# A change to a kernel

A Trainium2 kernel in raw Bass. Each change is traced through the code before it is run; then its result is given, and at the end why.

## The inputs

From the reference program:

~~~python
D_MODEL = 1024
BATCH = 1
SEQ = 256
DEPTH = 1
D_FF = 2816
A_HEADS = 8
A_HEAD_DIM = 64
A_WIDTH = A_HEADS * A_HEAD_DIM
MOBA_BLOCK = 256
MOBA_TOPK = 3
Q_CHUNK = 64
G_GROUPS = 8
G_CHUNK = 128
G_WIDTH = 512
G_GROUP_DIM = G_WIDTH // G_GROUPS
IN_WIDTH = 3 * A_WIDTH + 2 * G_WIDTH
N_BRANCHES = 2
EPS = 1e-6
N_META = 16
NORM_EPS = 1e-6
HG_HEADS = 8
HG_DK = D_MODEL // HG_HEADS
HG_DV = D_MODEL // HG_HEADS
HG_WIDTH = HG_HEADS * HG_DK
HG_CHUNK = 16
MLA_HEADS = 8
QK_NOPE = 128
QK_ROPE = 64
V_HEAD = 128
Q_LORA = 256
KV_LORA = 256
ROPE_THETA = 10000.0
ATTN_BLOCK = 128
FFN_HIDDEN = ((8 * D_MODEL + 3 * 256 - 1) // (3 * 256)) * 256
IN_SIZES = (HG_WIDTH, HG_WIDTH, HG_WIDTH, HG_WIDTH,
            Q_LORA, KV_LORA, QK_ROPE,
            D_MODEL, D_MODEL)
IN_COLS = sum(IN_SIZES)
_drawn_inputs = setup_inputs
def setup_inputs(seed=0):
    out = dict(first_inputs(seed))
    for name, value in second_inputs(seed + 1).items():
        if name != "x":
            out[name + "_2"] = value
    return out
def setup_inputs(seed=0):
    import zlib
    import numpy as np
    out = dict(_drawn_inputs(seed))
    spreads = {}
    factors = {'gmlp_ln_g': 6.617,
     'gmlp_ln_b': 8.0,
     'b_gate': 8.0,
     'b_gate_2': 8.0,
     'lb_logits_2': 16.969,
     'hg_norm_g_2': 26.184,
     'q_a_norm_g_2': 8.0,
     'kv_a_norm_g_2': 8.0,
     'mix_post_g_2': 3.463,
     'ffn_pre_g_2': 3.474,
     'ffn_post_g_2': 16.215}
    for name, (base, spread) in spreads.items():
        noise = np.random.default_rng([zlib.crc32(name.encode()), seed]).standard_normal(out[name].shape)
        drawn = base * np.exp(spread * noise) if base else spread * noise
        out[name] = __import__('jax').numpy.asarray(drawn.astype(out[name].dtype))
    for name, factor in factors.items():
        out[name] = (out[name] * factor).astype(out[name].dtype)
    return out
~~~

## The kernel

This version passes the check below. Parts that the changes do not touch are left out, as marked.

~~~python
from contextlib import ExitStack
import numpy as np
import concourse.bass as bass
from concourse import mybir
F32 = mybir.dt.float32
F32R = mybir.dt.float32r
ALU = mybir.AluOpType
ACT = mybir.ActivationFunctionType
AX_X = mybir.AxisListType.X
P = 128
D = 1024
DC = D // P
SEQ = 256
META = 16
L2 = SEQ + META
# ... lines 16 to 20 left out
NT = SEQ // P
EPS = 1e-6
AH, AD = 8, 64
AW = AH * AD
GG, GC, GW = 8, 128, 512
GD = GW // GG
# ... lines 27 to 48 left out
T_MASK, T_COS, T_SIN, T_LVL = 0, L2, 2 * L2, 3 * L2
# ... lines 50 to 58 left out
    row = np.arange(P)
# ... lines 60 to 64 left out
        for half in range(2 if h else 0):
# ... lines 66 to 88 left out
def program(nc, a, vec_d, id_d, tab_d, out):
    ctx = ExitStack()
    with ctx:
# ... lines 92 to 97 left out
        ps = ctx.enter_context(nc.psum_tensor("ps", [P, 8, 512], F32))
# ... lines 99 to 105 left out
        a_hi = sb("a_hi", [P, DC, SEQ], F32R)
        a_lo = sb("a_lo", [P, DC, SEQ], F32R)
# ... lines 108 to 111 left out
        ident = sb("ident", [P, P], F32)
# ... lines 113 to 124 left out
        mask = tab[:, T_MASK:T_MASK + L2]
# ... lines 126 to 131 left out
        def view(at, *dims):
            n = int(np.prod(dims))
            v = ar[:, at:at + n]
            if len(dims) == 1:
                return v
            names = "abcd"[:len(dims)]
            return v.rearrange("p (" + " ".join(names) + ") -> p " + " ".join(names),
                               **dict(zip(names, dims)))
# ... lines 140 to 146 stand in the diff
            return (x_hi[:, :, 0:SEQ], x_lo[:, :, 0:SEQ]) if f == 0 else (a_hi[:], a_lo[:])
        def first_rows(c):
            return ps[:, 4 + c // 2, SEQ * (c % 2):SEQ * (c % 2) + SEQ]
        def hidden_part(f, part, J):
            if J == PAIRS * f:
                return strided((a_hi, a_lo)[part][:] if f == 0 else (x_hi, x_lo)[part], (1040, 272, 272)[f], [(304, 368, 320)[f], 2], [1, SEQ])
# ... lines 153 to 155 left out
            return (a_hi, a_lo)[part][:, c:c + 2, :] if f == 0 else (x_hi, x_lo)[part][:, 4 + c:6 + c, 0:SEQ]
        def pair(v):
            return v.rearrange("p (c t) -> p c t", c=2)
        qT, kT = view(2048, 4, SEQ), view(3072, 4, SEQ)
        V1 = view(4096, NT, AW)
        uT = view(5120, 4, SEQ)
        vg = view(6144, NT, GW)
        gates = view(7168, 16, SEQ)
        S1 = view(11264, 4, 384)
        pT1 = view(12800, 4, 384)
        wsT = view(15360, GG, GC)
        gbias = view(16384, 4, GC)
        ln_g, ln_b = view(14336, GW), view(14848, GW)
        tA, tB = view(0, 1024), view(1024, 1024)
        tC, tD = view(11264, 1024), view(12288, 1024)
        meta = sb("meta", [P, 2, DC, META], F32)
        out_tok = view(2048, NT, D)
        q2, k2, f2 = view(0, HH, SEQ), view(2048, HH, L2), view(4224, HH, L2)
        gA = view(4224, DC, SEQ)
        Am = view(4224, 2, SEQ)
        cq, ckv, q_sw = view(4224, 2, SEQ), view(4736, 2, L2), view(5280, 4, SEQ)
        qn, hiT, hgs = view(6400, HH, SEQ), view(6400, HH, L2), view(6400, HH, SEQ)
        kn, yb = view(8576, HH, L2), view(8576, DC, SEQ)
        V2, V2m = view(10752, NT, D), view(12800, D)
        V2h = view(16896, 2, P)
        kmix = view(12800, HH, P)
        AT = view(13824, HH, 3, P)
        q_pe, k_pe, k_sw = view(13824, 4, SEQ), view(14848, L2), view(15120, L2)
        S2 = view(15120, 2, P + META + L2)
        pT2, pT2m = view(15952, 2, 384), view(16896, SEQ)
        mT = view(13824, 2, 512)
        mg = view(0, DC, SEQ)
        yp, pgb = view(4096, 4, 512), view(6144, D)
        K0 = P + META
# ... lines 190 to 192 left out
        def kick(at, width=SEQ):
            return [strided(v[:], at, [1, width]) for v in (a_hi, a_lo)]
# ... lines 195 to 206 left out
        def token_means():
            return ps[:, 4, SEQ:SEQ + 4].rearrange("p (i two) -> p i two", two=2)[:, :, 0]
# ... lines 209 to 226 left out
        def up(n, it, per=6):
# ... lines 228 to 237 left out
        def mixer1_act(act, split_hi, input_hi):
            n = N_MIX1
            def exps(g):
                act.wait_ge(s["s1_biased"], g + 1)
                for t in range(NT):
                    for o in range(4):
                        v = S1[:, o, P:] if t else S1[:, o, 0:P]
# ... lines 245 to 247 left out
            def copy_probs(g):
                for o in range(4):
                    act.wait_ge(s["p1_T"], 4 * g + o + 1)
# ... lines 251 to 257 stand in the diff
                    for half in range(2):
                        act.wait_ge(s["merged1b"], half + 1)
                        nc.scalar.activation(x_hi[:, 4 + 2 * half:6 + 2 * half, 0:SEQ], pair(tC[:, 512 * half:512 * half + 512]),
                                             ACT.Copy).then_inc(s["m_hi"], 1)
                if i == 25:
                    input_hi(a_hi, vec[:, VEC["ffn2_norm"]:], 8, [3])
# ... lines 264 to 267 left out
                if 22 <= i < 25:
                    input_hi(a_hi, vec[:, VEC["ffn2_norm"]:], 8, [i - 22])
# ... lines 270 to 277 left out
                if i == 10:
# ... lines 279 to 284 left out
                    nc.scalar.activation(small[:, 58:60], small[:, 49:57:4], ACT.Sqrt, bias=eps[:]).then_inc(s["std_ready"], 1)
# ... lines 286 to 291 left out
                if i == 15:
                    act.wait_ge(s["gm_ready"], 1)
                    act.wait_ge(s["kick_read"], 1)
                    nc.scalar.activation(a_hi[:, 4:8, :], tA.rearrange("p (c t) -> p c t", c=4), ACT.Copy).then_inc(s["gm_hi"], 1)
# ... lines 296 to 299 left out
                        nc.scalar.activation(gates[:, c, :], gates[:, c, :], ACT.Sigmoid,
                                             bias=vec[:, VEC["b_gate"] + c:VEC["b_gate"] + c + 1]).then_inc(s["gsig_done"], 1)
        def mixer1_dve(dve, split_lo, seq, input_lo, residual, inverse):
# ... lines 303 to 310 stand in the diff
                seq(nc.vector.reciprocal(lb[:, 3, :], lb[:, 3, :]))
                seq(nc.vector.tensor_tensor(lb[:, 4, :], lb[:, 1, :], lb[:, 3, :], ALU.mult))
# ... lines 313 to 322 stand in the diff
                seq(nc.vector.tensor_tensor(meta[:, 0], meta[:, 0], gp, ALU.mult))
                nc.vector.tensor_copy(x_hi[:, :, SEQ:L2], meta[:, 0]).then_inc(s["meta_hi"], 1)
                dve.wait_ge(s["meta_hi"], 1)
                nc.vector.tensor_tensor(x_lo[:, :, SEQ:L2], meta[:, 0], x_hi[:, :, SEQ:L2].bitcast(F32),
                                        ALU.subtract).then_inc(s["meta_lo"], 1)
            def group_scores(g):
# ... lines 329 to 343 stand in the diff
            def group_probs(g):
                dve.wait_ge(s["exp1_done"], 8 * (g + 1))
                seq(nc.vector.reciprocal(small[:, 24:32], small[:, 16:24]))
                r0 = small[:, 24:28].unsqueeze(2).to_broadcast([P, 4, P])
                r1 = small[:, 28:32].unsqueeze(2).to_broadcast([P, 4, SEQ])
                nc.vector.tensor_tensor(S1[:, :, 0:P], S1[:, :, 0:P], r0, ALU.mult).then_inc(s["p1_ready"], 1)
# ... lines 350 to 356 stand in the diff
                dve.wait_ge(s["gelu_done"], 2)
                for t in range(NT):
                    st, mv = small[:, 32 + 8 * t:38 + 8 * t], small[:, 48 + 4 * t:50 + 4 * t]
                    seq(nc.vector.bn_stats(st, vg[:, t, :]))
                    nc.vector.bn_aggr(mv, st).then_inc(s["ln_stats"], 1)
            def layer_norm_apply():
                dve.wait_ge(s["std_ready"], 4)
                nc.vector.reciprocal(small[:, 60:62], small[:, 58:60]).then_inc(s["rstd_ready"], 1)
                dve.wait_ge(s["rstd_ready"], 4)
                for t in range(NT):
# ... lines 367 to 371 left out
                nc.vector.tensor_tensor(x_lo[:, c0:c1, 0:SEQ], src.rearrange("p (c t) -> p c t", t=SEQ), x_hi[:, c0:c1, 0:SEQ].bitcast(F32),
                                        ALU.subtract).then_inc(s["m_lo"], 1)
            def spatial_gate():
# ... lines 375 to 381 stand in the diff
            dve.wait_ge(s["tab_loaded"], 16)
            inverse(2)
            inverse(3, rcol[:, 1, 0:2], rcol[:, 0, 0:2])
            dve.wait_ge(s["rstd_ready"], 3)
            for i in range(26):
                if i != 21:
                    dve.wait_ge(s["slab_used"], n + i + 1)
                if i < 4:
                    dst = (qT, kT)[i // 2][:, 2 * (i % 2):2 * (i % 2) + 2, :]
                    nc.vector.tensor_tensor(dst, acc(i), bc2, ALU.mult).then_inc(s["evac"], 1)
                elif i < 6 or i in (8, 9):
                    dst, j = (V1, i - 4) if i < 6 else (vg, i - 8)
                    for t in range(NT):
# ... lines 395 to 398 left out
                    nc.vector.tensor_tensor(uT[:, 2 * (i - 6):2 * (i - 5), :], acc(i), bc2, ALU.mult).then_inc(s["evac"], 1)
                elif i < 18:
                    nc.vector.tensor_tensor(gates[:, 2 * (i - 10):2 * (i - 9), :], acc(i), bc2, ALU.mult).then_inc(s["evac"], 1)
                elif i < 22:
# ... lines 403 to 407 left out
                        nc.vector.tensor_tensor((tA, tB, tC)[i - 18], y, gt, ALU.mult).then_inc(s["evac"], 1)
                    if i == 19:
                        dve.wait_ge(s["evac"], 20)
                        nc.vector.tensor_tensor(tA, tA, tB, ALU.add).then_inc(s["merged1"], 1)
# ... lines 412 to 414 left out
                    if i == 21:
                        dve.wait_ge(s["evac"], 21)
                        for half in range(2):
# ... lines 418 to 428 left out
                            nc.vector.tensor_tensor(tC[:, v], tC[:, v], tD[:, v], ALU.add).then_inc(s["merged1b"], 1)
# ... lines 430 to 460 left out
                if i == 15:
                    spatial_gate()
                    dve.wait_ge(s["gm_hi"], 1)
                    nc.vector.tensor_tensor(a_lo[:, 4:8, :], tA.rearrange("p (c t) -> p c t", c=4),
                                            a_hi[:, 4:8, :].bitcast(F32), ALU.subtract).then_inc(s["gm_lo"], 1)
        def mixer2_act(act, split_hi, load_table):
# ... lines 467 to 482 left out
            for i in range(2, 43):
                if i in (36, 37):
                    split_hi(n + i + 3)
                if 35 <= i < 39:
                    j = i - 35
                    act.wait_ge(s["merged2"], j + 1)
                    nc.scalar.activation(x_hi[:, 2 * j:2 * j + 2, 0:SEQ], pair(mT[:, j % 2, :]), ACT.Copy).then_inc(s["m2_hi"], 1)
# ... lines 490 to 517 left out
                if i == 7:
                    act.wait_ge(s["xhi_done"], 25)
                    nc.scalar.activation(kick(1552)[0], x_hi[:, 0, 0:SEQ].bitcast(F32), ACT.Copy).then_inc(s["kick_hi"], 1)
# ... lines 521 to 525 left out
                if i == 3:
                    act.wait_ge(s["cmean_mm"], 1)
                    for dst, src in ((r_q, ps[:, 2, 0:SEQ]), (r_kv, ps[:, 3, 0:L2]),
                                     (rcol[:, 0, 2:5], ps[:, 6, 0:6].rearrange("p (t two) -> p t two", two=2)[:, :, 0])):
                        nc.scalar.activation(dst, src, ACT.Sqrt, scale=float(D // QL), bias=eps[:]).then_inc(s["cstd_ready"], 1)
# ... lines 531 to 562 left out
                if i == 26:
                    act.wait_ge(s["slab_used"], n + i + 1)
                    nc.scalar.activation(kick(1296)[0], x_hi[:, 0, 0:SEQ].bitcast(F32), ACT.Copy).then_inc(s["kick_hi"], 1)
# ... lines 566 to 598 left out
                if i == 31:
                    for b in range(2):
                        act.wait_ge(s["o_final"], b + 1)
                        if b:
                            act.wait_ge(s["kick_read"], 2)
                        nc.scalar.activation(a_hi[:, 4 * b:4 * b + 4, :], q2[:, 4 * b:4 * b + 4, :], ACT.Copy).then_inc(s["o_hi"], 1)
# ... lines 605 to 608 left out
        def mixer2_dve(dve, split_lo, seq, inverse, input_lo):
# ... lines 610 to 622 left out
                nc.vector.tensor_tensor(turned(dst[:, :, m + P:]), src[:, :, P:SEQ], bc(r[:, m + P:], 2), ALU.mult).then_inc(s["evac"], 1)
            def pair_scores(p):
# ... lines 625 to 630 left out
                for t, (v, src, m, _) in enumerate(parts):
                    nc.vector.scalar_tensor_tensor(out=v, in0=src, scalar=MLA_SCALE, in1=m, op0=ALU.mult, op1=ALU.add).then_inc(s["s2_masked"], 1)
# ... lines 633 to 637 left out
                for t, (v, _, _, nk) in enumerate(parts):
# ... lines 639 to 641 left out
                    nc.vector.tensor_tensor(v, v, r.unsqueeze(2).to_broadcast([P, 2, nk]), ALU.mult).then_inc(s["p2_ready"], 1)
# ... lines 643 to 648 left out
            def forget(j):
# ... lines 650 to 652 left out
                nc.vector.tensor_scalar(k2[:, 2 * j:2 * j + 2, :], f2[:, 2 * j:2 * j + 2, :], -1.0, 1.0, ALU.mult,
                                        ALU.add).then_inc(s["f_ready"], 1)
            def level(l):
# ... lines 656 to 659 left out
                else:
# ... lines 661 to 666 left out
                    for half, (lo, hi) in enumerate(ranges):
                        o, f = blocks(k2, lo, hi)[:, :, :, half, :], blocks(f2, lo, hi)[:, :, :, 1 - half, 0:1]
                        nc.vector.tensor_tensor(o, o, f.to_broadcast(list(o.shape)), ALU.mult).then_inc(s["k_scaled"], 1)
# ... lines 670 to 674 left out
                    if l == len(LEVELS) - 1:
                        dve.wait_ge(s["f_total"], l)
                        tot = f2[:, :, X0:X0 + 1].to_broadcast([P, HH, META])
                        nc.vector.tensor_tensor(meta[:, 0], k2[:, :, 0:META], tot, ALU.mult).then_inc(s["hg_ready"], 1)
# ... lines 679 to 702 left out
                nc.vector.tensor_tensor(dst[:, :, w - SEQ:], acc(j, SEQ), bc(R2[:, X0:], 2), ALU.mult).then_inc(s["evac"], 1)
            for j, (_, _, sqs, _, _, _, o) in enumerate(latent):
                dve.wait_ge(s["csq_done"], j + 1)
                nc.vector.tensor_tensor(o, sqs[:, 0, :], sqs[:, 1, :], ALU.add).then_inc(s["css_ready"], 1)
# ... lines 707 to 714 left out
            for i in range(2, 43):
# ... lines 716 to 719 left out
                    nc.vector.tensor_tensor(k_pe[:, X0:], ps[:, 7, 0:SEQ], R2[:, X0:], ALU.mult).then_inc(s["evac"], 1)
# ... lines 721 to 723 left out
                elif i in (5, 6):
# ... lines 725 to 728 left out
                    nc.vector.tensor_tensor(q_pe[:, 2 * j:2 * j + 2, :], pair(ps[:, 12 - i, :]), bc(r_q, 2), ALU.mult).then_inc(s["evac"], 1)
                elif i in (7, 8):
# ... lines 731 to 738 left out
                    if i == 7:
                        dve.wait_ge(s["xlo_done"], 25)
                        nc.vector.tensor_copy(kick(1552)[1], x_lo[:, 0, 0:SEQ].bitcast(F32)).then_inc(s["kick_lo"], 1)
# ... lines 742 to 746 left out
                    nc.vector.tensor_tensor(kn[:, 4 * j:4 * j + 2, :], ps[:, k:k + 2, 0:L2], bc(r_kv, 2), ALU.mult).then_inc(s["evac"], 1)
# ... lines 748 to 752 left out
                    nc.vector.tensor_tensor(gB[:, 2 * j:2 * j + 2, :], acc(i, SEQ), bc(R2[:, X0:], 2), ALU.mult).then_inc(s["evac"], 1)
# ... lines 754 to 759 left out
                    nc.vector.tensor_tensor(yb[:, 2 * j:2 * j + 2, :], acc(i, SEQ), gB[:, 2 * j:2 * j + 2, :], ALU.mult).then_inc(s["evac"], 1)
                elif 27 <= i < 31:
# ... lines 762 to 764 left out
                    nc.vector.tensor_tensor(hgs[:, 2 * j:2 * j + 2, :], acc(i, SEQ), bc(R2[:, X0:], 2), ALU.mult).then_inc(s["evac"], 1)
                    if j == 0:
                        nc.vector.tensor_copy(kick(1296)[1], x_lo[:, 0, 0:SEQ].bitcast(F32)).then_inc(s["kick_lo"], 1)
                elif 31 <= i < 35:
                    j = i - 31
                    nc.vector.tensor_tensor(gA[:, 2 * j:2 * j + 2, :], acc(i, SEQ), bc(R2[:, X0:], 2), ALU.mult).then_inc(s["evac"], 1)
                elif 35 <= i < 39:
# ... lines 772 to 776 left out
                    nc.vector.tensor_tensor(m, acc(i, SEQ), gA[:, 2 * j:2 * j + 2, :], ALU.mult).then_inc(s["evac"], 1)
                    dve.wait_ge(s["evac"], E2 + i + 1)
                    nc.vector.tensor_tensor(m, m, yb[:, 2 * j:2 * j + 2, :], ALU.add).then_inc(s["merged2"], 1)
# ... lines 780 to 825 left out
                if i == 31:
                    for b in range(2):
                        dve.wait_ge(s["o_hi"], b + 1)
                        nc.vector.tensor_tensor(a_lo[:, 4 * b:4 * b + 4, :], q2[:, 4 * b:4 * b + 4, :],
                                                a_hi[:, 4 * b:4 * b + 4, :].bitcast(F32), ALU.subtract).then_inc(s["o_lo"], 1)
# ... lines 831 to 835 left out
            for b in range(4):
                v, hb = mg[:, 2 * b:2 * b + 2, :], h[:, 2 * b:2 * b + 2, :]
                if b == 0:
                    for c in range(2):
                        nc.vector.tensor_tensor(mg[:, c, :], mg[:, c, :], r, ALU.mult).then_inc(s["mg_scaled"], 1)
                        dve.wait_ge(s["mg_scaled"], c + 1)
                        nc.vector.tensor_tensor(h[:, c, :], h[:, c, :], mg[:, c, :], ALU.add).then_inc(s[("h_first", "h_new")[c]], 1)
# ... lines 843 to 848 left out
                nc.vector.tensor_tensor(hb, hb, v, ALU.add).then_inc(s["h_new"], 1)
                if b > 1:
                    input_lo(b - 1, g, 32, (a_hi, a_lo))
            input_lo(3, g, 32, (a_hi, a_lo))
# ... lines 853 to 855 left out
        def _(sp):
            xs = a["x"][0].rearrange("(i p) d -> p i d", p=P)
            w0 = a["ffn1_w_gate"][0].rearrange("(k p) c -> p k c", p=P)[:, :, 0:256]
            for half in range(2):
                c, k = slice(512 * half, 512 * half + 512), slice(4 * half, 4 * half + 4)
                sp.dma_start(x_tok[:, :, c], xs[:, :, c]).then_inc(s[f"x_loaded{half}"], 16)
                done = slab_in[0] if half else s["slab0_in"]
                sp.dma_start(wview(stage, 0, DC)[:, k, :], w0[:, k, :]).then_inc(done, 16)
            def load(n, src, dst=None, it=None):
                if n >= RING or it is not None:
                    sp.wait_ge(s["lo_ready"], up(max(n - RING + 1, 1), it))
                if dst is None:
                    dst = wview(stage, n, src.shape[1])
                sp.dma_start(dst, src).then_inc(slab_in[n % RING], 16)
# ... lines 870 to 873 left out
            def ffn_loads(f, wg, g0, wu, u0, wd):
# ... lines 875 to 877 left out
                with sp.Fori(0, (PAIRS - 1) // 2) as it:
# ... lines 879 to 883 left out
            def first_ffn_loads(wg, wu, wd):
                for c in range(2):
                    dst = wview(stage, 1, DC)[:, :, P * c:P * c + P]
                    sp.dma_start(dst, cols(wu, P * c, P)).then_inc(slab_in[1] if c else s["slab1_in"], 16)
                load(2, cols(wg, 256))
                for J in range(1, PAIRS):
                    if J > 1:
                        load(3 * J - 1, cols(wg, 256 * J))
                    load(3 * J, cols(wu, 256 * J))
# ... lines 893 to 899 stand in the diff
            first_ffn_loads(a["ffn1_w_gate"][0], a["ffn1_w_up"][0], a["ffn1_w_down"][0])
            n = N_MIX1
            for i in range(10):
# ... lines 903 to 914 left out
            gb0 = ga0 + D
# ... lines 916 to 931 left out
            for i in range(NT):
                for b in range(2):
                    c = slice(512 * b, 512 * b + 512)
                    sp.wait_ge(s["out_copied"], 2 * i + b + 1)
                    sp.dma_start(out[0, P * i:P * (i + 1), c], out_tok[:, i, c]).then_inc(s["store_done"], 16)
            sp.wait_ge(s["store_done"], 2 * 16 * NT)
        @block.gpsimd
        def _(pool):
# ... lines 940 to 959 left out
            nc.gpsimd.memset(ones[:], 1.0 / D).then_inc(s["ones_ready"], 1)
            sum_squares(ssx, sq, "sq_done", 0, DC - 4, "ss_first")
            pool.wait_ge(s["ws_loaded"], 16)
            nc.gpsimd.affine_select(out=ws, in_=ws, compare_op=ALU.is_ge, fill=0.0, base=0,
                                    pattern=[[0, GG], [-1, GC]], channel_multiplier=1).then_inc(s["ws_masked"], 1)
# ... lines 965 to 967 left out
            pool.wait_ge(s["ws_T"], 1)
# ... lines 969 to 976 left out
            nc.gpsimd.tensor_tensor(vg, vg, ln_b.unsqueeze(1).to_broadcast([P, NT, GW]), ALU.add).then_inc(s["vln_ready"], 1)
# ... lines 978 to 985 left out
            for part, (v, sw, cos, sin) in enumerate(((k_pe, k_sw, tab[:, T_COS:T_COS + L2], tab[:, T_SIN:T_SIN + L2]),
# ... lines 987 to 996 left out
                nc.gpsimd.tensor_tensor(v, v, sw, ALU.add).then_inc(s["rope_done"], 1)
# ... lines 998 to 1024 left out
        def _(act):
# ... lines 1026 to 1029 left out
            act.dma_start(ident[:], id_d).then_inc(s["id_loaded"], 16)
# ... lines 1031 to 1058 left out
            def root(mean, src, dst=std[:, 0, X0:], loaded=False):
# ... lines 1060 to 1062 left out
                nc.scalar.activation(dst, src, ACT.Sqrt, bias=eps[:]).then_inc(s["std_ready"], 1)
            def ffn(f, lookahead=True):
# ... lines 1065 to 1068 left out
                def hidden_hi(J, m, it=None):
# ... lines 1070 to 1072 left out
                    nc.scalar.activation(hidden_part(f, 0, J), pair(hid), ACT.Copy).then_inc(s["hid_hi_done"], 1)
# ... lines 1074 to 1118 left out
            def first_squares(b):
                act.wait_ge(s["xlo_done"], 2 * b + 2)
                nc.scalar.activation(sq[:, 2 * b:2 * b + 2, :], pair(ps[:, 4 + b, :]), ACT.Square).then_inc(s["sq_done"], 1)
# ... lines 1122 to 1147 left out
            nc.scalar.activation(kick(1296)[0], x_hi[:, 0, 0:SEQ].bitcast(F32), ACT.Copy).then_inc(s["kick_hi"], 1)
# ... lines 1149 to 1160 left out
            nc.scalar.activation(std[:, 1, 0:META], ps[:, 5, 0:META], ACT.Sqrt, bias=eps[:]).then_inc(s["std_ready"], 1)
# ... lines 1162 to 1165 left out
            for c in range(2):
                act.wait_ge(s[("h_first", "h_new")[c]], (1, 17)[c])
                nc.scalar.activation(a_hi[:, c, :], h[:, c, :], ACT.Copy, scale=g[:, c:c + 1]).then_inc(s["xhi_done"], 1)
# ... lines 1169 to 1178 left out
            for b in range(4):
# ... lines 1180 to 1185 left out
                if b % 2:
                    i = b // 2
                    act.wait_ge(s["ysum_done"], i + 1)
                    nc.scalar.activation(rcol[:, 0, i:i + 1], small[:, 40 + i:41 + i], ACT.Sqrt, scale=1.0 / D, bias=eps[:]).then_inc(s["y_std"], 1)
        @block.vector
        def _(dve):
# ... lines 1192 to 1218 left out
            def inverse(k, dst=rstd[:, 0, X0:], src=std[:, 0, X0:]):
                dve.wait_ge(s["std_ready"], k)
# ... lines 1221 to 1288 left out
            def residual(b, scale, y=None):
                hb = h[:, 2 * b:2 * b + 2, :]
                nc.vector.scalar_tensor_tensor(out=hb, in0=pair(ps[:, 4 + b, :]) if y is None else y, scalar=scale, in1=hb,
                                               op0=ALU.mult, op1=ALU.add).then_inc(s["h_new"], 1)
            def add_squares2(b):
# ... lines 1294 to 1301 left out
                if b == 3:
                    dve.wait_ge(s["ss_ready"], 4)
                    nc.vector.scalar_tensor_tensor(out=ss2, in0=ss[:, 0, X0:], scalar=EPS, in1=ss2,
                                                   op0=ALU.mult, op1=ALU.add).then_inc(s["ss2_ready"], 1)
# ... lines 1306 to 1353 left out
            nc.vector.tensor_tensor(ss[:, 0, X0:], ss[:, 0, X0:], ss[:, 1, X0:], ALU.add).then_inc(s["ss_ready"], 1)
# ... lines 1355 to 1371 left out
            nc.vector.tensor_copy(kick(1296)[1], x_lo[:, 0, 0:SEQ].bitcast(F32)).then_inc(s["kick_lo"], 1)
# ... lines 1373 to 1379 left out
            for i in range(NT):
                for b in range(2):
                    j = 2 * i + b
                    dve.wait_ge(s["ysq_done"], j + 1)
                    if b:
                        nc.vector.tensor_tensor(small[:, 40 + i:41 + i], small[:, 31 + j:32 + j], small[:, 32 + j:33 + j],
                                                ALU.add).then_inc(s["ysum_done"], 1)
# ... lines 1387 to 1391 left out
                for b in range(2):
# ... lines 1393 to 1395 left out
                    nc.vector.scalar_tensor_tensor(out=o, in0=yp[:, j, :], scalar=rcol[:, 1, i:i + 1], in1=o,
                                                   op0=ALU.mult, op1=ALU.add).then_inc(s["out_copied"], 1)
        @block.tensor
        def _(pe):
# ... lines 1400 to 1405 left out
            def feature_slab(n, outs, src=(x_hi[:, :, 0:SEQ], x_lo[:, :, 0:SEQ]), it=None, parts_base=None, parts="xlo_done", counts=range(1, DC + 1), first_done=None, one_bank=False, kick=None, kick_read=False):
                if n == 0:
                    pe.wait_ge(s["lo0_ready"], 1)
                else:
                    slab_ready(n, it)
                wh, wl = wview(w_hi, n, DC), wview(w_lo, n, DC)
                if parts_base is not None:
                    for k in range(DC):
                        if n == 0 and k in (2, 4):
                            pe.wait_ge(s["lo0_ready"], k // 2 + 1)
                        if n == 0 and k == 6:
                            slab_ready(n)
                        pe.wait_ge(s[parts], parts_base + counts[k])
                        for c in range(2):
                            last = products(outs[c], wh[:, k, P * c:P * c + P], wl[:, k, P * c:P * c + P],
                                            src[0][:, k, :], src[1][:, k, :], k == 0, k == DC - 1, skip=True)
                    last.then_inc(s["slab_used"], 1)
                    return
                if kick is not None:
                    for c in range(2):
                        last = products(outs[c], wh[:, 0, P * c:P * c + P], wl[:, 0, P * c:P * c + P], kick[0], kick[1], c == 0 or not one_bank, False, skip=True)
                    if kick_read:
                        last.then_inc(s["kick_read"], 1)
                    for c in range(2):
                        for k in range(1, DC):
                            last = products(outs[c], wh[:, k, P * c:P * c + P], wl[:, k, P * c:P * c + P],
                                            src[0][:, k, :], src[1][:, k, :], False, k == DC - 1, skip=True)
                    last.then_inc(s["slab_used"], 1)
                    return
                for c in range(2):
                    for k in range(DC):
                        last = products(outs[c], wh[:, k, P * c:P * c + P], wl[:, k, P * c:P * c + P],
                                        src[0][:, k, :], src[1][:, k, :], k == 0, k == DC - 1)
                    if first_done is not None and c == 0:
                        last.then_inc(s[first_done], 1)
                last.then_inc(s["slab_used"], 1)
# ... lines 1442 to 1497 left out
            def halves(bank):
                return [ps[:, bank, 0:SEQ], ps[:, bank, SEQ:2 * SEQ]]
# ... lines 1500 to 1525 left out
            def ffn(f, base, norm, rec):
                n, J0 = N_FFN[f], PAIRS * f
                def gate(J, m, it=None, first=False):
# ... lines 1529 to 1532 left out
                    outs = [ps[:, 2, 0:SEQ], ps[:, 3, 0:SEQ]] if first else halves(J % 2)
# ... lines 1534 to 1542 left out
                if f == 0:
                    gate(J0, n, first=True)
                    second_slab(halves(0), ffn_input(f), lambda: late_mean(norm, "sq_done", ps[:, 7, 0:SEQ]))
# ... lines 1546 to 1548 left out
                for b in range(2):
                    J = J0 + 1 + b
                    gate(J, n + 2 + 3 * b)
                    upward(J, n + 3 + 3 * b)
                    if f == 0 and b == 0:
                        pe.wait_ge(s["h_new"], 4)
                        pe.wait_ge(s["std_ready"], rec)
                    down_slab(f, n + 4 + 3 * b, J - 1, first=b == 0)
                with pe.Fori(0, (PAIRS - 3) // 2) as it:
                    for b in range(2):
                        J = J0 + 3 + b
# ... lines 1560 to 1566 left out
            def token_slab(n, outs):
                slab_ready(n)
                wh, wl = wview(w_hi, n, DC), wview(w_lo, n, DC)
                for t in range(NT):
                    t0 = P * t
                    for k in range(DC):
                        last = products(outs[t], x_hi[:, k, t0:t0 + P], x_lo[:, k, t0:t0 + P], wh[:, k, :], wl[:, k, :],
                                        k == 0, k == DC - 1)
                last.then_inc(s["slab_used"], 1)
            def branch_slab(n, c0, banks, nk=4, parts=None):
                slab_ready(n)
                wh, wl = wview(w_hi, n, nk), wview(w_lo, n, nk)
                for c in range(4):
                    o = ps[:, banks + c // 2, SEQ * (c % 2):SEQ * (c % 2) + SEQ]
                    for k in range(nk):
                        last = products(o, wh[:, k, P * c:P * c + P], wl[:, k, P * c:P * c + P],
                                        a_hi[:, c0 + k, :], a_lo[:, c0 + k, :], k == 0, k == nk - 1)
# ... lines 1584 to 1586 left out
            def mixer1():
                n = N_MIX1
                def scores(g):
# ... lines 1590 to 1614 stand in the diff
                        for j in range(3):
                            last = nc.tensor.transpose(ps[:, 4 + o, P * j:P * j + P], S1[:, o, P * j:P * j + P], ident[:])
                        last.then_inc(s["p1_T"], 1)
                def attend(g):
                    pe.wait_ge(s["p1_copied"], 4 * g + 4)
                    for c2 in range(2):
# ... lines 1621 to 1627 stand in the diff
                def spatial():
                    pe.wait_ge(s["vln_ready"], 3)
# ... lines 1630 to 1658 stand in the diff
                        if i == 19:
                            pe.wait_ge(s["gm_lo"], 1)
                        branch_slab(n + i, 4 * (i % 2), k)
# ... lines 1662 to 1669 stand in the diff
                        pe.wait_ge(s["meta_T_copied"], 1)
                        scores(0)
                    if i == 8:
# ... lines 1673 to 1686 stand in the diff
                xs, xf = (x_hi[:, :, 0:SEQ], x_lo[:, :, 0:SEQ]), (x_hi, x_lo)
                def one_chunk_slab(n, o):
                    slab_ready(n)
# ... lines 1690 to 1693 left out
                def q_slab(n, banks, rope_bank):
                    slab_ready(n)
                    wh, wl = wview(w_hi, n, 2, 768), wview(w_lo, n, 2, 768)
                    for j in range(4):
                        o = ps[:, banks + j // 2, SEQ * (j % 2):SEQ * (j % 2) + SEQ]
                        for k in range(2):
                            c = NOPE * j
                            products(o, wh[:, k, c:c + NOPE], wl[:, k, c:c + NOPE], a_hi[:, k, :], a_lo[:, k, :], k == 0, k == 1)
                    for j in range(2):
                        for k in range(2):
                            c = 4 * NOPE + 2 * ROPE * j
                            last = products(ps[:, rope_bank, SEQ * j:SEQ * j + SEQ], wh[:, k, c:c + P], wl[:, k, c:c + P], a_hi[:, k, :], a_lo[:, k, :], k == 0, k == 1)
                    last.then_inc(s["slab_used"], 1)
                def kv_slab(n, banks, spare, i):
                    slab_ready(n)
                    wh, wl = wview(w_hi, n, 2), wview(w_lo, n, 2)
                    ch, cl = kv_part(a_hi), kv_part(a_lo)
# ... lines 1711 to 1729 left out
                def scores(p):
                    for hh in range(2):
                        hd = 2 * p + hh
                        nc.tensor.matmul(ps[:, 5 + hh, 0:K0], qn[:, hd, 0:P], kn[:, hd, 0:K0], start=True, stop=False, skip_group_check=True)
                        nc.tensor.matmul(ps[:, 5 + hh, K0:K0 + L2], qn[:, hd, P:], kn[:, hd, :], start=False, stop=False, skip_group_check=True)
                    for c, t, nk in ((0, 0, K0), (K0, P, L2)):
                        for hh in range(2):
                            r = ROPE * hh
                            last = nc.tensor.matmul(ps[:, 5 + hh, c:c + nk], q_pe[r:r + ROPE, p, t:t + P], k_pe[r:r + ROPE, 0:nk],
                                                    start=False, stop=True, skip_group_check=True)
                    last.then_inc(s["s2_mm"], 1)
# ... lines 1741 to 1838 left out
                for i in range(2, 43):
                    if i == 3:
                        pe.wait_ge(s["std_ready"], 7)
# ... lines 1842 to 1863 left out
                    elif i < 39:
# ... lines 1865 to 1876 left out
                        feature_slab(n + i, [ps[:, k, 0:SEQ], ps[:, k + 1, 0:SEQ]], src,
                                     kick=kick(1552) if i == 9 else kick(1296) if i in (28, 31, 32) else None, kick_read=i == 32)
# ... lines 1879 to 1945 left out
            nc.tensor.transpose(ps[:, 0, 0:NVEC], vrows[0:NVEC, :], ident[0:NVEC, 0:NVEC]).then_inc(s["vec_T"], 1)
# ... lines 1947 to 1991 left out
~~~

## The check

Each version is built for the chip and then run in the instruction-level simulator with its race detector on. The run must end, and the outputs must be finite and agree with the reference within bounds. A version can fail by a data race, a semaphore race, a deadlock, NaN or inf, wrong values, a read of memory that it has not written, or a refusal by the build. The simulator fills memory that was never written with NaN and refuses most reads of bytes that still belong to an earlier tile.

## Change 1, to the kernel above

~~~diff
--- before.py
+++ after.py
@@ -140,7 +140,7 @@
         x_tok = view(0, NT, D)
         vrows = view(2048, P)
         ws = view(14336, GG, GC)
-        meta_tok = view(7168, D)
+        meta_tok = view(7168, P)
         ga_s, ga_a = view(0, 512), view(512, 512)
         up_s, hid = view(1024, 512), view(1536, 512)
         def ffn_input(f):
@@ -251,7 +251,7 @@
                     nc.scalar.copy(pT1[:, o, :], ps[:, 4 + o, 0:384]).then_inc(s["p1_copied"], 1)
             def attn_hi(g):
                 act.wait_ge(s["pv1_mm"], g + 1)
-                nc.scalar.activation(a_hi[:, 2 * g:2 * g + 2, :].rearrange("p c t -> p (c t)"), ps[:, 4, :],
+                nc.scalar.activation(a_hi[:, 2 * g:2 * g + 2, :].rearrange("p c t -> p (c t)"), ps[:, 7, :],
                                      ACT.Copy).then_inc(s["attn_hi"], 1)
             for i in range(26):
                 if i == 21:
@@ -303,8 +303,8 @@
             n = N_MIX1
             bc2 = rstd[:, 0, X0:].unsqueeze(1).to_broadcast([P, 2, SEQ])
             def acc(i):
-                k = 6 if i == 2 else 2 * (i % 2)
-                return ps[:, k:k + 2, 0:SEQ]
+                k = 2 * (i % 2)
+                return pair(ps[:, 6, :]) if i == 2 else ps[:, k:k + 2, 0:SEQ]
             def forget_bounds():
                 dve.wait_ge(s["lb_exp"], 1)
                 seq(nc.vector.tensor_tensor(lb[:, 3, :], lb[:, 1, :], lb[:, 2, :], ALU.add))
@@ -313,10 +313,10 @@
                 seq(nc.vector.tensor_scalar(lb[:, 5, :], lb[:, 4, :], -1.0, 1.0, ALU.mult, ALU.add))
             def spatial_weights_and_meta():
                 dve.wait_ge(s["ws_T"], 1)
-                nc.vector.tensor_copy(wsT.rearrange("p g i -> p (g i)"), ps[:, 6:8, :].rearrange("p b i -> p (b i)")).then_inc(s["ws_T_copied"], 1)
-                dve.wait_ge(s["meta_T"], 1)
+                nc.vector.tensor_copy(wsT.rearrange("p (two g) i -> p two (g i)", two=2), ps[:, 5:8:2, :]).then_inc(s["ws_T_copied"], 1)
+                dve.wait_ge(s["std_ready"], 3)
                 gp = vec[:, VEC["mix_pre_g_2"]:VEC["mix_pre_g_2"] + DC].unsqueeze(2).to_broadcast([P, DC, META])
-                nc.vector.tensor_copy(meta[:, 0], ps[:, 5, 0:P].rearrange("p (c t) -> p c t", c=DC)).then_inc(s["meta_T_copied"], 1)
+                nc.vector.tensor_copy(meta[:, 0], ps[:, 4, 3 * P:].rearrange("p (c t) -> p c t", c=DC)).then_inc(s["meta_T_copied"], 1)
                 dve.wait_ge(s["meta_T_copied"], 1)
                 seq(nc.vector.tensor_tensor(meta[:, 1], meta[:, 0], meta[:, 0], ALU.mult))
                 nc.vector.tensor_reduce(ss[:, 1, 0:META], meta[:, 1].rearrange("p c t -> p t c"), AX_X, ALU.add)
@@ -329,15 +329,13 @@
                 dve.wait_ge(s["s1_mm"], g + 1)
                 if g:
                     dve.wait_ge(s["p1_T"], 4)
-                m0 = mask[:, L2 - P:].unsqueeze(1).to_broadcast([P, 2, P])
+                m0 = mask[:, L2 - P:].unsqueeze(1).to_broadcast([P, 4, P])
                 m1 = mask[:, L2 - SEQ:].unsqueeze(1).to_broadcast([P, 4, SEQ])
-                for b in range(2):
-                    nc.vector.scalar_tensor_tensor(out=S1[:, 2 * b:2 * b + 2, 0:P],
-                                                   in0=ps[:, 6 + b, 0:SEQ].rearrange("p (h k) -> p h k", h=2),
-                                                   scalar=AD ** -0.5, in1=m0, op0=ALU.mult, op1=ALU.add).then_inc(s["s1_masked"], 1)
+                nc.vector.scalar_tensor_tensor(out=S1[:, :, 0:P], in0=ps[:, 6, :].rearrange("p (h k) -> p h k", h=4),
+                                               scalar=AD ** -0.5, in1=m0, op0=ALU.mult, op1=ALU.add).then_inc(s["s1_masked"], 1)
                 nc.vector.scalar_tensor_tensor(out=S1[:, :, P:], in0=ps[:, 4:6, :].rearrange("p b (h k) -> p (b h) k", h=2),
                                                scalar=AD ** -0.5, in1=m1, op0=ALU.mult, op1=ALU.add).then_inc(s["s1_masked"], 1)
-                dve.wait_ge(s["s1_masked"], 3 * g + 3)
+                dve.wait_ge(s["s1_masked"], 2 * g + 2)
                 nc.vector.reduce_max(small[:, 0:4], S1[:, :, 0:P], AX_X)
                 seq(nc.vector.reduce_max(small[:, 4:8], S1[:, :, P:], AX_X))
                 nc.vector.tensor_scalar(small[:, 8:16], small[:, 0:8], -1.0, None, ALU.mult).then_inc(s["s1_biased"], 1)
@@ -350,7 +348,7 @@
                 nc.vector.tensor_tensor(S1[:, :, P:], S1[:, :, P:], r1, ALU.mult).then_inc(s["p1_ready"], 1)
             def attn_lo(g):
                 dve.wait_ge(s["attn_hi"], g + 1)
-                nc.vector.tensor_tensor(a_lo[:, 2 * g:2 * g + 2, :].rearrange("p c t -> p (c t)"), ps[:, 4, :],
+                nc.vector.tensor_tensor(a_lo[:, 2 * g:2 * g + 2, :].rearrange("p c t -> p (c t)"), ps[:, 7, :],
                                         a_hi[:, 2 * g:2 * g + 2, :].rearrange("p c t -> p (c t)").bitcast(F32),
                                         ALU.subtract).then_inc(s["attn_lo"], 1)
             def layer_norm():
@@ -375,7 +373,7 @@
                 dve.wait_ge(s["mixed_mm"], 1)
                 dve.wait_ge(s["gelu_done"], 3)
                 t4 = tA.rearrange("p (c i t) -> p c i t", c=4, i=NT)
-                mixed = ps[:, 5:7, :].rearrange("p b (c i t) -> p (b c) i t", c=2, i=NT)
+                mixed = ps[:, 4:6, :].rearrange("p b (c i t) -> p (b c) i t", c=2, i=NT)
                 gb = gbias.unsqueeze(2).to_broadcast([P, 4, NT, P])
                 seq(nc.vector.tensor_tensor(t4, mixed, gb, ALU.add))
                 nc.vector.tensor_tensor(tA, tA, uT.rearrange("p c t -> p (c t)"), ALU.mult).then_inc(s["gm_ready"], 1)
@@ -893,7 +891,8 @@
                     load(3 * J + 1, rows(wd, 256 * (J - 1)))
                     if J == 3:
                         sp.dma_start(ws, a["gmlp_w_s"][0].rearrange("g i j -> i g j")).then_inc(s["ws_loaded"], 16)
-                        sp.dma_start(meta_tok[0:META, :], a["meta_tokens_2"]).then_inc(s["meta_loaded"], 16)
+                        for c in range(DC):
+                            sp.dma_start(meta_tok[META * c:META * c + META, :], a["meta_tokens_2"][:, P * c:P * c + P]).then_inc(s["meta_loaded"], 16)
                 last_rows(0, wd)
             def last_rows(n, wd):
                 load(n + FFN_SLABS - 1, rows(wd, 256 * (PAIRS - 1)))
@@ -1590,25 +1589,11 @@
                     pe.wait_ge(s["evac"], 4)
                     for c2 in range(2):
                         c = 2 * g + c2
-                        for half in range(2):
+                        for half, t in ((0, 0), (1, 1), (0, 1), (1, 0)):
                             r = AD * half
-                            nc.tensor.matmul(ps[:, 6 + half, P * c2:P * c2 + P], qT[r:r + AD, c, 0:P],
-                                             kT[r:r + AD, c, 0:P], start=True, stop=True)
-                        for half in range(2):
-                            r = AD * half
-                            last = nc.tensor.matmul(ps[:, 4 + half, SEQ * c2:SEQ * c2 + SEQ], qT[r:r + AD, c, P:],
-                                                    kT[r:r + AD, c, :], start=True, stop=True)
+                            o = ps[:, 4 + half, SEQ * c2:SEQ * c2 + SEQ] if t else ps[:, 6, SEQ * half + P * c2:SEQ * half + P * c2 + P]
+                            last = nc.tensor.matmul(o, qT[r:r + AD, c, P * t:P * t + P], kT[r:r + AD, c, 0:P * t + P], start=True, stop=True)
                     last.then_inc(s["s1_mm"], 1)
-                def spatial_weights_and_meta():
-                    pe.wait_ge(s["evac"], 3)
-                    pe.wait_ge(s["ws_masked"], 1)
-                    for g in range(GG):
-                        last = nc.tensor.transpose(ps[:, 6 + g // 4, P * (g % 4):P * (g % 4) + P], ws[:, g, :], ident[:])
-                    last.then_inc(s["ws_T"], 1)
-                    pe.wait_ge(s["meta_loaded"], 16)
-                    for c in range(DC):
-                        last = nc.tensor.transpose(ps[:, 5, META * c:META * c + META], meta_tok[0:META, P * c:P * c + P], ident[0:META, 0:META])
-                    last.then_inc(s["meta_T"], 1)
                 def turn_probs(g):
                     pe.wait_ge(s["p1_ready"], 2 * g + 2)
                     for o in range(4):
@@ -1621,7 +1606,7 @@
                         for t in range(NT):
                             for half in range(2):
                                 v, o = AD * (4 * g + 2 * c2 + half), 2 * half + c2
-                                out_ = ps[AD * half:AD * half + AD, 4, SEQ * c2 + P * t:SEQ * c2 + SEQ]
+                                out_ = ps[AD * half:AD * half + AD, 7, SEQ * c2 + P * t:SEQ * c2 + SEQ]
                                 probs = pT1[:, o, SEQ:] if t else pT1[:, o, 0:SEQ]
                                 last = nc.tensor.matmul(out_, V1[:, t, v:v + AD], probs, start=t == 0, stop=t == 1)
                     last.then_inc(s["pv1_mm"], 1)
@@ -1630,29 +1615,35 @@
                     for g in range(GG):
                         for t in range(NT):
                             c = g // 2
-                            o = ps[GD * (g % 2):GD * (g % 2) + GD, 5 + c // 2, SEQ * (c % 2) + P * t:SEQ * (c % 2) + P * t + P]
+                            o = ps[GD * (g % 2):GD * (g % 2) + GD, 4 + c // 2, SEQ * (c % 2) + P * t:SEQ * (c % 2) + P * t + P]
                             last = nc.tensor.matmul(o, vg[:, t, GD * g:GD * g + GD], wsT[:, g, :], start=True, stop=True)
                     last.then_inc(s["mixed_mm"], 1)
                 def mean():
+                    pe.wait_ge(s["meta_loaded"], 16 * DC)
+                    nc.tensor.transpose(ps[:, 4, 3 * P:], meta_tok, ident[:])
                     mean_mm(2, ps[:, 4, 0:SEQ])
                     for t in range(NT):
                         last = nc.tensor.matmul(ps[:, 4, SEQ + 2 * t:SEQ + 2 * t + 2], ss[:, 0, X0 + P * t:X0 + P * t + P],
                                                 ones[:, 0:2], start=True, stop=True)
                     last.then_inc(s["mean_done"], 1)
+                    pe.wait_ge(s["ws_masked"], 1)
+                    for g in range(GG):
+                        last = nc.tensor.transpose(ps[:, 5 + g // 4 * 2, P * (g % 4):P * (g % 4) + P], ws[:, g, :], ident[:])
+                    last.then_inc(s["ws_T"], 1)
                 x = (x_hi[:, :, 0:SEQ], x_lo[:, :, 0:SEQ])
                 first_slabs(n, [[ps[:, b, 0:SEQ] for b in (0, 1)], [ps[:, b, 0:SEQ] for b in (2, 3)]], [x, x], 8, mean)
                 for i in range(2, 26):
                     if 3 <= i < 22:
                         pe.wait_ge(s["evac"], i - 1)
-                    k = 6 if i == 2 else 2 * (i % 2)
-                    outs = [ps[:, k, 0:SEQ], ps[:, k + 1, 0:SEQ]]
+                    k = 2 * (i % 2)
+                    outs = halves(6) if i == 2 else [ps[:, k, 0:SEQ], ps[:, k + 1, 0:SEQ]]
                     if i in (4, 5, 8, 9):
                         token_slab(n + i, outs)
                     elif i < 18:
                         if i == 2:
                             pe.wait_ge(s["kick_hi"], 1)
                             pe.wait_ge(s["kick_lo"], 1)
-                        feature_slab(n + i, outs, kick=kick(1296) if i in (2, 6, 10, 11, 14, 15, 16) else None, kick_read=i == 16)
+                        feature_slab(n + i, outs, one_bank=i == 2, kick=kick(1296) if i in (2, 6, 10, 14, 15) else None, kick_read=i == 15)
                     elif i < 22:
                         if i == 18:
                             pe.wait_ge(s["attn_lo"], 2)
@@ -1662,8 +1653,6 @@
                     else:
                         o = mixer_out(i - 22)
                         feature_slab(n + i, [o[:, 0, :], o[:, 1, :]], parts_base=0 if i == 22 else None, parts="m_lo", counts=(1, 1, 1, 1, 2, 2, 3, 3))
-                    if i == 3:
-                        spatial_weights_and_meta()
                     if i == 4:
                         pe.wait_ge(s["std_ready"], 3)
                         pe.wait_ge(s["ws_T_copied"], 1)
@@ -1673,14 +1662,12 @@
                         turn_probs(0)
                     if i == 9:
                         attend(0)
-                    if i == 10:
-                        pe.wait_ge(s["attn_lo"], 1)
                         scores(1)
                     if i == 13:
+                        pe.wait_ge(s["attn_lo"], 1)
                         turn_probs(1)
                     if i == 14:
                         attend(1)
-                    if i == 15:
                         spatial()
             def mixer2():
                 n = N_MIX2
~~~

### Trace

1. Hunks, in order.
- `meta_tok` becomes 128 columns at 7168.
- `attn_hi` reads bank 7 instead of bank 4.
- `acc(2)` is `pair(ps[:, 6, :])`, one bank.
- `wsT` is copied from banks 5 and 7. `meta` is copied from bank 4, columns 384:512, behind `std_ready` 3 instead of `meta_T`.
- `group_scores` has one operation over bank 6, with `s1_masked` at 2 per group.
- `attn_lo` reads bank 7. `mixed` reads banks 4 and 5.
- Eight meta DMAs replace one.
- `scores` is reordered and its t=0 part packed into bank 6. The PE `spatial_weights_and_meta` is removed. `attend` writes bank 7, `spatial` writes banks 4 and 5, and `mean` gains the transposes.
- Slab 2 uses `halves(6)` and `one_bank`. The kick set is 2, 6, 10, 14, 15, with `kick_read` at 15.
- `scores(1)` moves to i=9, its `attn_lo` wait to i=13, and `spatial` to i=14.

2. Meta layout. DMA c writes partitions 16c..16c+15 from columns 128c..128c+127, so eight DMAs fill all 128x128. The transpose gives out[p, 16c+t] = meta[t, 128c+p], which matches `"p (c t) -> p c t", c=DC`. The wait is `16 * DC` = 128, the sum of all eight completions; the Trainium skill's DMA page says a partial count proves nothing, and this is the full one. The input is fully written and `ident[:]` is 128x128, so no unwritten byte enters the transpose. Gates are written at 7168 only after slab 10, later in PE order.

3. Could bank 4 be in use when `mean` transposes? Its former reader is `residual(0, ...)` on `ps[:, 4, :]`, which updates h before x_hi and x_lo are made. The body of `first_slabs` is left out. Any x chunk that its products consume follows that residual. The mean matmul has `start=True` in the same bank, but that clears bits, not data: columns 384:512 survive the writes at 0:256 and 256:260. Nothing accumulates on the transposed columns.

4. ws transposes use `5 + g // 4 * 2`: g=0..3 in bank 5, g=4..7 in bank 7. They follow the mean matmuls, which need all squares of h and therefore all four residual reads. `rearrange("p (two g) i -> p two (g i)")` is [128,2,512], equal to `ps[:, 5:8:2, :]`. The order of g matches. Bank 6 holds slab 2 and is not addressed.

5. Removed waits: `evac` 3 existed because slab 2 filled banks 6 and 7; it now fills only bank 6. `ws_masked` is kept. `meta_T` is replaced: the meta transpose precedes the matmul that raises `ws_T`, and PE matmuls complete in order, so `ws_T` 1 covers it. `std_ready` 3 puts the DVE read after ACT's reads of the means in bank 4. Could the new `ws_masked` wait stall everything? Pool does `affine_select` after `ws_loaded`, issued in the FFN at J=3, and before its own `ws_T` wait. `mean_done` is raised before PE's wait, so the inverse path is not held. The Pool lines 940 to 959 are not visible.

6. Slab 2, `one_bank=True`: the c=0 kick starts with True, the c=1 kick with `c == 0 or not one_bank` = False. The start clears the whole bank's bits, then c=1 meets clear bits in 256:512 and overwrites. Later k values use False and add to both. No second start destroys the c=0 sum. `acc(2)` is [128,2,256], as are its destination and `bc2`.

7. `scores(0)` at i=4 waits `std_ready` 3, `ws_T_copied`, `meta_T_copied` and `evac` 4. These free bank 4, banks 5 and 7, and bank 6 (slab 2 is evac 3). For t=0 the column is 256*half+128*c2, so h = 2*half+c2; for t=1 the bank is 4+half, again o = 2*half+c2. The keys are 0:128 and 0:256. S1 thus keeps its order. `s1_masked` reaches 2 and 4, equal to `2 * g + 2`.

8. Row tiles: half 0 uses rows 0-63, half 1 rows 64-127, both writing bank 6. The Trainium skill's PSUM page says different row tiles must not write one bank at once. Streaming by N, with the two row tiles running in parallel: (0,0) 0-128 to bank 6; (1,1) 0-256 to bank 5; (0,1) 128-384 to bank 4; (1,0) 256-384 to bank 6; the next (0,0) 384-512 to bank 6. The bank 6 windows touch at 384 but do not overlap in this model. Nothing but queue order separates them, so this is a narrow margin rather than a proof; issue pairing puts another tile's work between most, though not between the last pair. The addresses are disjoint, so the values do not depend on it.

9. Group 1. `attend(0)` waits `p1_copied` 4, so banks 4..7 are copied out before it writes bank 7. `scores(1)` then writes banks 4, 5 and 6, disjoint from bank 7, which ACT and DVE read for attn 0. S1 is overwritten by DVE only after `p1_T` 4. `turn_probs(1)` at i=13 writes bank 7 again; `attn_lo` 1 covers both bank 7 reads, since DVE's follows `attn_hi`. `p1_ready` 4 covers the score reads.

10. `spatial` at i=14 follows `attend(1)` with `p1_copied` 8, so banks 4 and 5 are free while bank 7 is read by ACT. `mixed = ps[:, 4:6, :]` agrees with `4 + c // 2`. Does its wait `vln_ready` 3 need slab 15? The call sites of `layer_norm_apply` are left out. ACT computes the root at i=10, and DVE can reach iteration 14 without slab 15. No printed line closes a cycle. Mixer output banks at i≥22 follow `attn_lo` 2 and `gm_lo`.

11. Kick: ACT's `gm_hi` overwrites `a_hi[:, 4:8, :]`, columns 1024..2047, including the kick at 1296..1551, behind `kick_read` 1. The last kick reader is now slab 15, which raises it; slabs 11 and 16 read x chunk 0 directly. Attn writes 0..1023, clear of it. Slab 15 does not wait on `gm_hi`, so no cycle forms. The mixer2 count stays 2.

12. Weighing: no certain fault appears. The riskiest new access is the bank 6 sharing by two row tiles in `scores`, closed only by the order `((0, 0), (1, 1), (0, 1), (1, 0))`; after it comes the earlier `vln_ready` wait. For bank 7, `pe.wait_ge(s["attn_lo"], 1)` at i=13 closes the reuse. The forecast is a pass, with remaining risk of a bank conflict or an unseen cycle.

Verdict before the run: it passes the check (chance of passing: 74 in 100).

### Result

The version failed with a data race.

~~~text
PsumBankConflict: PSUM bank conflict (core 0): PE WRITE(ps) and the earlier PE WRITE(ps) both use PSUM bank 6, partitions 0-31, and nothing orders them: the earlier instruction is PE instruction #1873 and engine PE is only synchronized with PE instructions through #1824. PSUM collision: two Tensor Engine matmuls from different row tiles (stationary operands at SBUF partitions 0 and 64, tiling mode 64x128) write the same PSUM bank quadrant (partitions 0-127 and 0-127) without ordering. The PE array runs different row tiles of one tiling mode concurrently; on trn2 this is NRT error 1004 (PSUM_COLLISION) at 4 or more fp32 columns per matmul and silently wrong sums at 1-2 columns.
Prior Instruction I-4069 :  PE Matmult wait:S[evac]>=4 out=[dt.float32@ps_set+3072:[[4096, 128], [1, 128]]] in=[dt.float32@ar_set+3072:[[17408, 64], [1, 128]], dt.float32@ar_set+2048:[[17408, 64], [1, 128]]] start_tensor_calc=True stop_tensor_calc=True tile_size=(64, 128) tile_position=(0, 0) 
Current Instruction I-4072 :  PE Matmult out=[dt.float32@ps_set+3328:[[4096, 128], [1, 128]]] in=[dt.float32@ar_set+1117184:[[17408, 64], [1, 128]], dt.float32@ar_set+1116160:[[17408, 64], [1, 128]]] start_tensor_calc=True stop_tensor_calc=True tile_size=(64, 128) tile_position=(64, 0) 
~~~

## Trying a fix

Step 8 found this in `scores`. Prior I-4069 is `(0, 0)` at row tile 0, offset 3072, bank 6; current I-4072 is `(1, 0)` at row tile 64, offset 3328. PE's synchronization reaches only #1824. One completion wait must separate the halves; `meta_T` is free.

~~~diff
--- before.py
+++ after.py
@@ -1588,10 +1588,14 @@
                 def scores(g):
                     pe.wait_ge(s["evac"], 4)
-                    for c2 in range(2):
-                        c = 2 * g + c2
-                        for half, t in ((0, 0), (1, 1), (0, 1), (1, 0)):
+                    for half, t in ((0, 0), (1, 1), (0, 1), (1, 0)):
+                        if half and not t:
+                            pe.wait_ge(s["meta_T"], g + 1)
+                        for c2 in range(2):
+                            c = 2 * g + c2
                             r = AD * half
                             o = ps[:, 4 + half, SEQ * c2:SEQ * c2 + SEQ] if t else ps[:, 6, SEQ * half + P * c2:SEQ * half + P * c2 + P]
                             last = nc.tensor.matmul(o, qT[r:r + AD, c, P * t:P * t + P], kT[r:r + AD, c, 0:P * t + P], start=True, stop=True)
+                        if not half and not t:
+                            last.then_inc(s["meta_T"], 1)
                     last.then_inc(s["s1_mm"], 1)
                 def turn_probs(g):
~~~

Both half-0 writes to bank 6 now precede the increment, and both half-1 writes follow the wait, so no row-tile switch in that bank is left to queue order. `meta_T` reaches 1 and then 2, matching `g + 1`, provided no left-out line uses it. `s1_mm` stays on the last matmul. The order of independent outputs changes, not their addresses. The main remaining risk is the earlier `spatial`, whose `vln_ready` producer is partly hidden. Chance of passing: 86 in 100.

The patched version passed the check.

The run confirms the increment and wait on `meta_T`, and no cycle; the patched version was not run on a chip. The patch cures the fault and keeps the bank 6 packing. It rules out overlap between the halves' t=0 matmuls. "must separate the halves" is too strong: separate banks, as in the deleted `6 + half`, would also do, but `scores(1)` would then have to wait for `attn_lo` 1, because bank 7 now holds the output of `attend(0)`. "`meta_T` is free" was a guess at left-out lines.

## Why change 1 failed

The deciding rule is on the Trainium skill's PSUM page: software has to order writes from different row tiles to one bank, disjoint columns or not. Before the change, `ps[:, 6 + half, P * c2:P * c2 + P]` gave each row tile its own bank, so no order was needed.

The page says real overlap raises an error at four or more columns. Whether this interleaving truly overlaps on a chip is unclear and not run.

The trace in hindsight. Step 8 found the place and the rule, then let a timing model outweigh them: "The bank 6 windows touch at 384 but do not overlap in this model." It assumed streaming by N without checking it. It admitted "Nothing but queue order separates them", which is exactly what the rule does not accept across row tiles.

Its close, "The addresses are disjoint, so the values do not depend on it", draws a false conclusion from a true premise. The PSUM page counts collisions per bank and quadrant, and reports the error or wrong sums for row tiles that collide. Step 12 repeated the mistake by calling the issue order a closing line.

The `vln_ready` cycle feared in steps 10 and 12 does not form: the patched version keeps `spatial()` at i=14, and its run ended and passed.

To carry over. When matmuls whose operands start at different partitions, such as 0 and 64, are packed into fewer PSUM banks, list bank and quadrant per row tile. Writes from two row tiles of one tiling mode to one bank and quadrant are a fault when no wait, direct or through another engine, and no explicit drain orders them, whatever the columns or issue order.
